# A change to a kernel

A Trainium2 kernel in raw Bass for eight cores. Each change is traced through the code before it is run; then its result is given, and at the end why.

## The inputs

From the reference program:

~~~python
D_MODEL = 1024
BATCH = 16
SEQ = 2048
DEPTH = 1
ATTN_Q_HEADS = 8
ATTN_KV_HEADS = 2
ATTN_HEAD_DIM = 64
WINDOW = 128
REL_BUCKETS = 32
REL_MAX_DIST = 128
DN_HEADS = 4
DN_HEAD_DIM = 128
DN_CONV = 4
DN_CHUNK = 64
D_FF = 2816
FFN_CONV = 3
RMS_EPS = 1e-6
L2_EPS = 1e-6
N_MOD = 6
NEG_INF = -1e30
ATTN_Q_DIM = ATTN_Q_HEADS * ATTN_HEAD_DIM
ATTN_KV_DIM = ATTN_KV_HEADS * ATTN_HEAD_DIM
DN_DIM = DN_HEADS * DN_HEAD_DIM
IN_SPLIT_SIZES = (ATTN_Q_DIM, ATTN_KV_DIM, ATTN_KV_DIM, 3 * DN_DIM, DN_DIM, DN_HEADS, DN_HEADS, D_MODEL, D_MODEL)
IN_DIM = sum(IN_SPLIT_SIZES)
def setup_inputs(seed: int = 0) -> dict:
    key = jax.random.key(seed)
    ks = jax.random.split(key, 22)
    f32 = jnp.float32
    L = DEPTH
    def normal(k, shape, scale):
        return jax.random.normal(k, shape, f32) * scale
    def gain(k, shape):
        return 1.0 + 0.05 * jax.random.normal(k, shape, f32)
    dt = jnp.exp(jax.random.uniform(ks[11], (L, DN_HEADS), f32, math.log(1e-3), math.log(1e-1)))
    return {
        'x': normal(ks[0], (BATCH, SEQ, D_MODEL), 1.0),
        'c': normal(ks[1], (BATCH, D_MODEL), 1.0),
        'ada_w': normal(ks[2], (L, D_MODEL, N_MOD * D_MODEL), 0.5 * D_MODEL ** -0.5),
        'ada_b': normal(ks[3], (L, N_MOD * D_MODEL), 0.02),
        'norm_mix_pre': gain(ks[4], (L, D_MODEL)),
        'norm_mix_post': gain(ks[5], (L, D_MODEL)),
        'norm_ffn_pre': gain(ks[6], (L, D_MODEL)),
        'norm_ffn_post': gain(ks[7], (L, D_MODEL)),
        'w_in': normal(ks[8], (L, D_MODEL, IN_DIM), D_MODEL ** -0.5),
        'dn_conv_w': normal(ks[9], (L, DN_CONV, 3 * DN_DIM), DN_CONV ** -0.5),
        'dn_a_log': jnp.log(jax.random.uniform(ks[10], (L, DN_HEADS), f32, 1.0, 16.0)),
        'dn_dt_bias': dt + jnp.log(-jnp.expm1(-dt)),
        'dn_norm_w': gain(ks[12], (L, DN_HEAD_DIM)),
        'attn_sinks': normal(ks[13], (L, ATTN_Q_HEADS), 1.0),
        'rel_bias': normal(ks[14], (REL_BUCKETS, ATTN_Q_HEADS), 0.5),
        'w_attn_branch': normal(ks[15], (L, ATTN_Q_DIM, D_MODEL), ATTN_Q_DIM ** -0.5),
        'w_dn_branch': normal(ks[16], (L, DN_DIM, D_MODEL), DN_DIM ** -0.5),
        'w_out': normal(ks[17], (L, D_MODEL, D_MODEL), D_MODEL ** -0.5),
        'ffn_w_up': normal(ks[18], (L, D_MODEL, 2 * D_FF), D_MODEL ** -0.5),
        'ffn_conv_w': normal(ks[19], (L, FFN_CONV, 2 * D_FF), FFN_CONV ** -0.5),
        'ffn_w_down': normal(ks[20], (L, D_FF, D_MODEL), D_FF ** -0.5),
    }
~~~

## The kernel

This version passes the check below. Parts that the changes do not touch are left out, as marked.

~~~python
import contextlib
import numpy as np
import concourse.bass as bass
import concourse.mybir as mybir
from concourse.bass_utils import run_bass_kernel_spmd
F32 = mybir.dt.float32
BF16 = mybir.dt.bfloat16
AF = mybir.ActivationFunctionType
ALU = mybir.AluOpType
D = 1024
KC = 8
SEQ = 2048
NSEQ = 2
T = 512
NB = T // 128
NT = SEQ // T
NTILES = NSEQ * NT
DFF = 2816
NPAIR = DFF // 128
RMS_EPS = 1e-6
L2_EPS = 1e-6
BIG = 30000.0
LOGQ = -0.5 * float(np.log(128.0))
AQ, AK, AV, DQ, DK, DV, DZ, DBETA, DA, GA, GD = 0, 512, 640, 768, 1280, 1792, 2304, 2816, 2820, 2824, 3848
V_ADAB, V_NMP, V_NMPOST, V_NFP, V_NFPOST, V_DNC, V_FFC, V_DNW, NV = 0, 48, 56, 64, 72, 80, 128, 260, 261
C_ID, C_U, C_M1S, C_M2, C_J, NCONST = 0, 128, 256, 384, 512, 640
NSLOT = 4
AHEAD = NSLOT - 1
def _t5_bucket(dist):
    dist = np.maximum(dist, 0)
    max_exact = 16
    scaled = np.log(np.maximum(dist, 1).astype(np.float32) / np.float32(max_exact)) / np.float32(np.log(128 / 16))
    large = max_exact + (scaled.astype(np.float32) * np.float32(16)).astype(np.int32)
    large = np.minimum(large, 31)
    return np.where(dist < max_exact, dist, large)
# ... lines 36 to 60 left out
    def __init__(self, sem, marks):
        self.sem = sem
        self.marks = marks
        self.n = 0
    def up(self, mark):
        assert self.marks[self.n % len(self.marks)] == mark, (self.marks, self.n, mark)
        self.n += 1
        return self.sem, 1
    def at(self, mark, rnd=0):
        return self.sem, rnd * len(self.marks) + self.marks.index(mark) + 1
class Met:
    def __init__(self, eng):
        self.eng = eng
        self.seen = {}
    def wait_ge(self, sem, value):
        if self.seen.get(sem.name, 0) < value:
            self.eng.wait_ge(sem, value)
            self.seen[sem.name] = value
def v3(u, a, b):
    return u[:, 0:a * b].rearrange("p (a b) -> p a b", a=a, b=b)
def r4(u):
    return u[:, 0:512].rearrange("p (h i) -> p h i", h=4)
BASE = ["q", "kvg", "dq", "dk", "dv", "z", "wa0", "ga0", "wa1", "ga1", "wd0", "gd0", "wd1", "gd1"]
WO = ["wo0", "wo1"]
UPS = [f"up{j}" for j in range(11)]
DNS = [f"dn{j}" for j in range(6)]
def _ada(v):
    return [f"ada{v}_0", f"ada{v}_1"]
UNITS = [(0, n) for n in _ada(0) + _ada(1) + BASE + _ada(2) + WO + _ada(3) + _ada(4) + UPS + _ada(5) + DNS]
UNITS += [(t, n) for t in range(1, NTILES) for n in BASE + WO + UPS + DNS]
UNIT_NO = {u: i for i, u in enumerate(UNITS)}
DN_PH = 24
# ... lines 93 to 105 left out
MIX = _mix_order()
def build_program():
    nc = bass.Bass("TRN2", target_bir_lowering=False)
    def dram(name, shape, dt=F32, kind="ExternalInput"):
        return nc.dram_tensor(name, list(shape), dt, kind=kind).ap()
# ... lines 111 to 127 left out
    def wv(w, c0, n):
        return w[:, c0:c0 + n].rearrange("(kc p) n -> p kc n", p=128)
# ... lines 130 to 156 left out
    with contextlib.ExitStack() as st:
        def sb(name, n, dt=F32):
            return st.enter_context(nc.sbuf_tensor(name, [128, n], dt))
# ... lines 160 to 187 left out
        wring = [sb(f"wr{i}", 4096, BF16) for i in range(NSLOT)]
        modv = [v3(sb(f"mod{v}", KC * NSEQ), KC, NSEQ) for v in range(6)]
        pn_ss = [sb(f"pnss{i}", 4) for i in range(2)]
        pn_r = [sb(f"pnr{i}", 4) for i in range(2)]
        po_ss = [sb(f"poss{i}", 2) for i in range(2)]
        po_r = [sb(f"por{i}", 1) for i in range(2)]
        den_r = [sb(f"den{i}", 4)[:, :] for i in range(2)]
        gset = sb("gset", 8)
        r0 = sb("r0", 4096)
        ov = sb("ov", 38400, BF16)
        def at_byte(off, n, dt):
            if dt == F32:
                return ov[:, off // 2:off // 2 + 2 * n].bitcast(F32)
            return ov[:, off // 2:off // 2 + n]
        xn = [r0[:, b * 1024:(b + 1) * 1024] for b in range(NB)]
        dF = [[r4(r0[:, (2 * j + i) * 512:(2 * j + i + 1) * 512]) for i in range(2)] for j in range(2)]
        m1 = v3(r0[:, 2048:4096].bitcast(BF16), KC, T)
# ... lines 205 to 213 left out
        bcol = v3(at_byte(28736, 16, F32), NB, 4)
        gtmp = v3(at_byte(28800, 16, F32), NB, 4)
        OV2 = 28928
        NCV = 8
# ... lines 218 to 223 left out
        sg_b = [at_byte(OV2 + 10240 + 2048 * i, 512, F32) for i in range(2)]
# ... lines 225 to 231 left out
        yt1 = [at_byte(OV2 + 4096 * i, D, F32) for i in range(2)]
# ... lines 233 to 243 left out
        ps = [st.enter_context(nc.psum_tensor(f"ps{i}", [128, 512], F32)) for i in range(8)]
        def sem(name):
            return st.enter_context(nc.semaphore(name))
        def sig(name, *marks):
            return Sig(sem(name), list(marks))
# ... lines 249 to 259 left out
        V_ada = sig("v_ada", "c0", "c1", "mod")
        V_gw = sig("v_gw", "gc", *[f"cb{k}" for k in range(8)])
        P_gw = sig("p_gw", "h0", "h1")
        A_gw = sig("a_gw", "h0", "h1")
        V_wc = sig("v_wc", "w")
        G_zero = sig("g_zero", "s", "sb", "hd", "hf")
        A_pn = sig("a_pn", "sq", "sqrt", "x0", "x2")
        V_pn = sig("v_pn", "var", "r", "x1", "x3")
        P_pn = sig("p_pn", *[f"t{k}" for k in range(KC)])
        A_u = sig("a_u", "u0", "u2", "u4", "u6")
        V_u = sig("v_u", "u1", "u3", "u5", "u7")
        P_in = sig("p_in", "q0", "q1", "q2", "q3", "k", "v", "g")
        A_in = sig("a_in", "q0", "q1", "q2", "q3", "k", "beta", "exp", "ln")
        V_in = sig("v_in", "v", "gtmp", "g")
        P_cv = sig("p_cv", "c")
        A_cv = sig("a_cv", "c")
        V_cv = sig("v_cv", "t0", "h0", "t1", "h1", "t2", "h2")
        A_cvs = sig("a_cvs", "s")
        G_cvq = sig("g_cvq", "q")
        P_cvn = sig("p_cvn", "n")
# ... lines 280 to 301 left out
        A_ma = sig("a_ma", "s")
        V_ma = sig("v_ma", "m")
        P_md = sig("p_md", "b", "g")
        A_md = sig("a_md", "s")
        V_md = sig("v_md", "m")
        G_md = sig("g_md", "m")
        P_wo = sig("p_wo", "h0", "h1")
        A_po = sig("a_po", "s0", "s1", "sqrt")
        V_po = sig("v_po", "sum", "var", "r", "y0", "y1")
        G_po = sig("g_po", "x")
        P_up = sig("p_up", "g", "v")
        A_up = sig("a_up", "ga", "g", "t0", "v")
        V_up = sig("v_up", "g0", "g1", "g2", "g3", "v0", "v1")
        G_up = sig("g_up", "v")
        A_ge = sig("a_ge", "g")
# ... lines 317 to 357 left out
        def unit_in(t, n):
            return landed[UNIT_NO[t, n]]
        def slot(t, n):
            return wring[UNIT_NO[t, n] % NSLOT]
        def vc(base, c):
            return vec[:, base + c:base + c + 1]
        def gb_first(t):
            return t % NT == 0
# ... lines 366 to 374 left out
        DWORDER = [(j, fcl) for j in range(6) for fcl in range(min(4, NPAIR - 4 * j))]
        block = st.enter_context(nc.Block())
        @block.tensor
        def _(pe):
            w = Met(pe)
            held = [()] * 8
            def take(b, *freed):
                for s, v in held[b]:
                    w.wait_ge(s, v)
                held[b] = freed
                return ps[b]
            def mm(o, lhsT, rhs, start=True, stop=True):
                return pe.matmul(out=o, lhsT=lhsT, rhs=rhs, start=start, stop=stop)
# ... lines 388 to 419 left out
            def gw(n):
                for hf in range(2):
                    pg = take(hf, A_gw.at(f"h{hf}", n))
                    for k4 in range(4):
                        w.wait_ge(*V_gw.at(f"cb{hf * 4 + k4}", n))
                        i = mm(pg[:, k4 * 128:(k4 + 1) * 128], xn[k4][:, 128 * hf:128 * hf + 128], ident)
                    i.then_inc(*P_gw.up(f"h{hf}"))
            def transposes(m):
                for b in range(NB):
                    w.wait_ge(*(V_pn if b % 2 else A_pn).at(f"x{b}", m))
                for kc in range(KC):
                    p = take(kc % 6, (V_u if kc % 2 else A_u).at(f"u{kc}", m))
                    for b in range(NB):
                        i = pe.transpose(out=p[:, b * 128:(b + 1) * 128], in_=xn[b][:, kc * 128:(kc + 1) * 128], identity=ident)
                    i.then_inc(*P_pn.up(f"t{kc}"))
            def uT_in(m, kc):
                w.wait_ge(*(V_u if kc % 2 else A_u).at(f"u{kc}", m))
            def proj(p, wu, c0, m):
                for kc in range(KC):
                    uT_in(m, kc)
                    i = mm(p[:, :], wu[:, kc, c0:c0 + 128], uT[:, kc, :], kc == 0, kc == KC - 1)
                return i
# ... lines 442 to 475 left out
            def zproj(t):
                w.wait_ge(*unit_in(t, "z"))
                for c in range(4):
                    p = take(c, A_z.at(f"z{c}", t))
                    proj(p, v3(slot(t, "z"), 8, 512), c * 128, 2 * t).then_inc(*P_z.up(f"z{c}"))
            def dn(t, b, ph):
                n = t * NB + b
                j, n = n % 2, n // 2
                S, PD, AD, VD, GD_ = dset[j], P_dn[j], A_dn[j], V_dn[j], G_dn[j]
# ... lines 485 to 523 left out
                elif 5 <= ph < 17:
                    l, half = divmod(ph - 5, 2)
                    l += 1
                    U = S["Ua" if l % 2 else "Ub"]
                    V = S["Va" if l % 2 else "Vb"]
# ... lines 529 to 628 left out
            def merge_d(t):
                for c in range(8):
                    n = t * 8 + c
                    hf, cc = divmod(c, 4)
                    w.wait_ge(*unit_in(t, f"wd{hf}"))
                    if c == 0:
                        for j in range(2):
                            w.wait_ge(*V_dn[j].at("y", (t * NB + 2 + j) // 2))
                    p = take((2 * c) % 6, V_md.at("m", n))
                    wb = v3(slot(t, f"wd{hf}"), 4, 512)
                    for kc in range(4):
                        i = mm(p[:, :], wb[:, kc, cc * 128:(cc + 1) * 128], ydT[:, kc, :], kc == 0, kc == 3)
                    i.then_inc(*P_md.up("b"))
                    w.wait_ge(*unit_in(t, f"gd{hf}"))
                    p = take((2 * c + 1) % 6, A_md.at("s", n))
                    proj(p, v3(slot(t, f"gd{hf}"), 8, 512), cc * 128, 2 * t).then_inc(*P_md.up("g"))
            def wout(t):
                for hf in range(2):
                    w.wait_ge(*unit_in(t, f"wo{hf}"))
                w.wait_ge(*G_md.at("m", t * 8 + 7))
                for b in range(NB):
                    m = (2 * t) * NB + b
                    for hf in range(2):
                        p = take((2 * b + hf) % 6, V_po.at(f"y{hf}", m))
                        wo = v3(slot(t, f"wo{hf}"), 8, 512)
                        for kc in range(KC):
                            i = mm(p[:, :], mT[:, kc, b * 128:(b + 1) * 128], wo[:, kc, :], kc == 0, kc == KC - 1)
                        i.then_inc(*P_wo.up(f"h{hf}"))
            def up(t):
                for pr in range(NPAIR):
                    n = t * NPAIR + pr
                    jj, pp = divmod(pr, 2)
                    w.wait_ge(*unit_in(t, f"up{jj}"))
                    wu = slot(t, f"up{jj}")[:, :].rearrange("p (kc two n) -> p kc two n", kc=8, two=2, n=256)
                    for two in range(2):
                        p = take((2 * pr + two) % 6, V_up.at("v0" if two else "g2", n))
                        proj(p, wu[:, :, two, :], pp * 128, 2 * t + 1).then_inc(*P_up.up("gv"[two]))
# ... lines 666 to 713 left out
        def _(act):
            w = Met(act)
            def copy(o, i, **kw):
                return act.activation(out=o, in_=i, func=AF.Copy, **kw)
            def fn(o, i, f, **kw):
                return act.activation(out=o, in_=i, func=f, **kw)
            def gw(n):
                g = g2w if n % 2 else g1w
                if n >= 2:
                    w.wait_ge(*V_po.at("y1", NTILES * NB - 1 if n % 2 == 0 and False else ((n // 2) * 2 * NT - (2 if n % 2 == 0 else 1)) * NB + 3))
                for hf in range(2):
                    w.wait_ge(*P_gw.at(f"h{hf}", n))
                    copy(g[:, hf * 512:(hf + 1) * 512], ps[hf][:, :]).then_inc(*A_gw.up(f"h{hf}"))
            def part1(m):
                xt = xh[(m // 2) % 2]
                if m % 2 == 0:
                    w.wait_ge(d_x[(m // 2) % 2], 16 * (m // 4 + 1))
                for b in range(NB):
                    if m % 2:
                        w.wait_ge(*G_po.at("x", (m - 1) * NB + b))
                    i = fn(xn[b][:, 0:512].bitcast(BF16), xt[:, b, :], AF.Square, accum_out=pn_ss[m % 2][:, b:b + 1])
                i.then_inc(*A_pn.up("sq"))
                w.wait_ge(*V_pn.at("var", m))
                fn(pn_r[m % 2][:, :], pn_r[m % 2][:, :], AF.Sqrt).then_inc(*A_pn.up("sqrt"))
                w.wait_ge(*V_pn.at("r", m))
                w.wait_ge(*A_pn.at("sq", m))
                for b in (0, 2):
                    copy(xn[b], xt[:, b, :], scale=pn_r[m % 2][:, b:b + 1]).then_inc(*A_pn.up(f"x{b}"))
            def part2(m):
                wcol, sh = (w2s, 3) if m % 2 else (w1s, 0)
                s = m // 2 // NT
                w.wait_ge(*V_wc.at("w", 2 * s + m % 2))
                for kc in (0, 2, 4, 6):
                    w.wait_ge(*P_pn.at(f"t{kc}", m))
                    fn(uT[:, kc, :], ps[kc % 6][:, :], AF.Identity, bias=modv[sh][:, kc, s:s + 1], scale=wcol[:, kc:kc + 1]).then_inc(*A_u.up(f"u{kc}"))
            def first_in(t):
                for c in range(4):
                    w.wait_ge(*P_in.at(f"q{c}", t))
                    copy(qT[:, c, :], ps[c][:, :], scale=0.125).then_inc(*A_in.up(f"q{c}"))
                w.wait_ge(*P_in.at("k", t))
                if t > 0:
                    w.wait_ge(*G_hal.at("k", t - 1))
                copy(kT[:, 128:128 + T], ps[4][:, :]).then_inc(*A_in.up("k"))
                w.wait_ge(*P_in.at("g", t))
                pg = ps[0][:, 0:NB * 8].rearrange("p (b c) -> p b c", c=8)
                fn(bcol, pg[:, :, 0:4], AF.Sigmoid).then_inc(*A_in.up("beta"))
                w.wait_ge(*V_in.at("gtmp", t))
                fn(gtmp, gtmp, AF.Exp).then_inc(*A_in.up("exp"))
                w.wait_ge(*A_in.at("exp", t))
                fn(gtmp, gtmp, AF.Ln, bias=1.0).then_inc(*A_in.up("ln"))
            def conv(t):
                if t > 0:
                    w.wait_ge(*G_po.at("x", (2 * t - 1) * NB + 3))
                for rnd in range(cv_rounds):
                    for c in (2 * (rnd - 4), 2 * (rnd - 4) + 1):
                        if 0 <= c < 8:
                            w.wait_ge(*A_cvl.at("l", t * 8 + c))
                            fn(cv_acc[c % NCV], cv_acc[c % NCV], AF.Exp, scale=-0.5, bias=(LOGQ if c < 4 else 0.0)).then_inc(*A_cve.up("e"))
                    for c in (2 * (rnd - 3), 2 * (rnd - 3) + 1):
                        if 0 <= c < 8:
                            w.wait_ge(*P_cvn.at("n", t * 8 + c))
                            w.wait_ge(*A_cvs.at("s", t * 12 + c))
                            fn(cv_acc[c % NCV], ps[4 + c % 2][:, :], AF.Ln, bias=L2_EPS).then_inc(*A_cvl.up("l"))
                    for c in (2 * (rnd - 2), 2 * (rnd - 2) + 1):
                        if 0 <= c < 12:
                            w.wait_ge(*V_cv.at("h2", t * 12 + c))
                            o = cv_sl[c % NCV] if c < 8 else dvT[:, c - 8, :]
                            fn(o, cv_acc[c % NCV], AF.Silu).then_inc(*A_cvs.up("s"))
                    for c in (2 * rnd, 2 * rnd + 1):
                        if c < 12:
# ... lines 784 to 789 left out
            def zproj(t):
                for c in range(4):
                    w.wait_ge(*P_z.at(f"z{c}", t))
                    fn(szT[:, c, :], ps[c][:, :], AF.Silu).then_inc(*A_z.up(f"z{c}"))
            def dn(t, b, ph):
                g = t * NB + b
                j, n = g % 2, g // 2
                S, PD, AD, VD, GD_ = dset[j], P_dn[j], A_dn[j], V_dn[j], G_dn[j]
# ... lines 798 to 831 left out
                elif ph == 20:
                    w.wait_ge(*VD.at("st", n))
                    copy(Sbf[(g + 1) % 2], Sst).then_inc(*AD.up("sbf"))
                    w.wait_ge(*PD.at("o", n))
                    fn(S["A"], r4(b1), AF.Square).then_inc(*AD.up("sq"))
                elif ph == 21:
                    w.wait_ge(*PD.at("ss", n))
                    fn(F0, r4(b1), AF.Ln, scale=1.0 / 128.0, bias=RMS_EPS).then_inc(*AD.up("ln"))
                elif ph == 22:
                    w.wait_ge(*AD.at("ln", n))
                    fn(F0, F0, AF.Exp, scale=-0.5).then_inc(*AD.up("exp"))
            def attn(t, b, ph):
                g = t * NB + b
                kbs = [1] if gb_first(t) and b == 0 else [0, 1]
                if ph < 2:
                    for kb in kbs:
                        s = sc_no[t, b, ph, kb]
                        w.wait_ge(*V_sc.at("s", s))
                        fn(pt_b[s % 4], r4(sc_b[s % 2]), AF.Exp).then_inc(*A_sc.up("p"))
                elif ph == 3:
                    w.wait_ge(*P_at.at("t", g))
                    copy(yaT[:, :, b * 128:(b + 1) * 128], r4(ps[4][:, :].bitcast(BF16))).then_inc(*A_at.up("t"))
            def merge_a(t, c, ph):
                n = t * 8 + c
                if ph == 0:
                    w.wait_ge(*P_ma.at("g", n))
                    if c >= 2:
                        w.wait_ge(*V_ma.at("m", n - 2))
                    fn(sg_b[c % 2], ps[4][:, :], AF.Sigmoid).then_inc(*A_ma.up("s"))
            def merge_d(t):
                for c in range(8):
                    n = t * 8 + c
                    w.wait_ge(*P_md.at("g", n))
                    if c < 2:
                        w.wait_ge(*V_ma.at("m", t * 8 + 6 + c))
                    else:
                        w.wait_ge(*G_md.at("m", n - 2))
                    fn(sg_b[c % 2], ps[(2 * c + 1) % 6][:, :], AF.Sigmoid).then_inc(*A_md.up("s"))
            def postnorm(q, banks, jk):
                for b in range(NB):
                    m = q * NB + b
                    for hf in range(2):
                        if banks is None:
                            w.wait_ge(*P_wo.at(f"h{hf}", (q // 2) * NB + b))
                            p = ps[(2 * b + hf) % 6]
                        else:
                            i8 = 2 * b + hf
                            w.wait_ge(*(P_dw.at(f"b{i8}", q // 2) if i8 < 7 else P_dwu.at("u", (q // 2) * 6 + 5)))
                            p = ps[i8]
                        if m > 0:
                            w.wait_ge(*A_po.at(f"s{hf}", m - 1))
                        if m > 1:
                            w.wait_ge(*V_po.at("sum", m - 2))
                        fn(jk[hf], p[:, :], AF.Square, accum_out=po_ss[m % 2][:, hf:hf + 1]).then_inc(*A_po.up(f"s{hf}"))
                    w.wait_ge(*V_po.at("var", m))
                    fn(po_r[m % 2][:, :], po_r[m % 2][:, :], AF.Sqrt).then_inc(*A_po.up("sqrt"))
            def up(t):
                for rnd in range(NPAIR + 2):
                    pr = rnd - 2
                    if pr >= 0:
                        n = t * NPAIR + pr
                        w.wait_ge(*V_up.at("g3", n))
                        fn(ffa[pr % 4][0], ffa[pr % 4][0], AF.Gelu_apprx_tanh).then_inc(*A_ge.up("g"))
                    pr = rnd
                    if pr < NPAIR:
                        n = t * NPAIR + pr
                        j = pr % 4
                        if pr >= 4:
                            w.wait_ge(*G_hid.at("h", n - 4))
                        w.wait_ge(*P_up.at("g", n))
                        p = ps[(2 * pr) % 6]
                        copy(ffa[j][0], p[:, :], scale=vc(V_FFC, 2 * 44 + pr)).then_inc(*A_up.up("ga"))
                        copy(hff[(t + 1) % 2][:, pr, :], p[:, T - 2:T]).then_inc(*A_up.up("g"))
                        ch = NPAIR + pr
                        w.wait_ge(*P_up.at("v", n))
                        p = ps[(2 * pr + 1) % 6]
                        copy(ffa[j][1], p[:, :], scale=vc(V_FFC, 2 * 44 + ch))
                        copy(hff[(t + 1) % 2][:, ch, :], p[:, T - 2:T])
                        if t > 0:
                            w.wait_ge(*A_up.at("v", n - NPAIR))
                        if gb_first(t):
                            w.wait_ge(*G_zero.at("hf", t // NT))
                        copy(fft[j][:, 0:1], hff[t % 2][:, ch, 1:2], scale=vc(V_FFC, 44 + ch)).then_inc(*A_up.up("t0"))
                        copy(fft[j][:, 1:T], p[:, 0:T - 1], scale=vc(V_FFC, 44 + ch)).then_inc(*A_up.up("v"))
            w.wait_ge(d_set[3], 16)
            fn(cact[:, :], cact[:, :], AF.Silu).then_inc(*A_set.up("cact"))
# ... lines 918 to 948 left out
        def _(dve):
            w = Met(dve)
            def tt(o, a, b, op):
                return dve.tensor_tensor(out=o, in0=a, in1=b, op=op)
            def ts(o, a, s1, op0, s2=None, op1=None):
                if op1 is None:
                    return dve.tensor_scalar(out=o, in0=a, scalar1=s1, scalar2=s2, op0=op0)
                return dve.tensor_scalar(out=o, in0=a, scalar1=s1, scalar2=s2, op0=op0, op1=op1)
            def stt(o, a, s, b, op0, op1):
                return dve.scalar_tensor_tensor(out=o, in0=a, scalar=s, in1=b, op0=op0, op1=op1)
            def cp(o, i):
                return dve.tensor_copy(out=o, in_=i)
            def ada_vec(v):
                for part in range(2):
                    w.wait_ge(*P_ada.at(f"r{part}", v))
                    cp(rows[part][0:NSEQ, :], ps[1 + part][0:NSEQ, :]).then_inc(*V_ada.up(f"c{part}"))
                w.wait_ge(*P_ada.at("t1", v))
                if v == 0:
                    w.wait_ge(d_set[1], 16)
                tt(modv[v], v3(ps[0], KC, NSEQ), vec[:, V_ADAB + 8 * v:V_ADAB + 8 * v + 8].unsqueeze(2).to_broadcast([128, KC, NSEQ]), ALU.add).then_inc(*V_ada.up("mod"))
            def gw(n):
                gv, vb = (5, V_NFPOST) if n % 2 else (2, V_NMPOST)
# ... lines 971 to 981 left out
            def wcol(n):
                s = n // 2
                wd, sv, vb = (w2s, 4, V_NFP) if n % 2 else (w1s, 1, V_NMP)
                w.wait_ge(*V_ada.at("mod", sv))
                if n >= 2:
                    w.wait_ge(*A_u.at("u6", 2 * NT * s - 2 + n % 2))
                    w.wait_ge(*V_u.at("u7", 2 * NT * s - 2 + n % 2))
                stt(wd[:, :], modv[sv][:, :, s], 1.0, vec[:, vb:vb + 8], ALU.add, ALU.mult).then_inc(*V_wc.up("w"))
            def part1(m):
                xt = xh[(m // 2) % 2]
                r = pn_r[m % 2][:, :]
                w.wait_ge(*A_pn.at("sq", m))
                ts(r, pn_ss[m % 2][:, :], 1.0 / D, ALU.mult, RMS_EPS, ALU.add).then_inc(*V_pn.up("var"))
                w.wait_ge(*A_pn.at("sqrt", m))
                dve.reciprocal(out=r, in_=r).then_inc(*V_pn.up("r"))
                w.wait_ge(*V_pn.at("r", m))
                for b in (1, 3):
                    ts(xn[b], xt[:, b, :], r[:, b:b + 1], ALU.mult).then_inc(*V_pn.up(f"x{b}"))
            def part2(m):
                wcl, sh = (w2s, 3) if m % 2 else (w1s, 0)
                s = m // 2 // NT
                w.wait_ge(*V_wc.at("w", 2 * s + m % 2))
                w.wait_ge(*V_ada.at("mod", sh))
                for kc in (1, 3, 5, 7):
                    w.wait_ge(*P_pn.at(f"t{kc}", m))
                    ts(uT[:, kc, :], ps[kc % 6][:, :], wcl[:, kc:kc + 1], ALU.mult, modv[sh][:, kc, s:s + 1], ALU.add).then_inc(*V_u.up(f"u{kc}"))
            def first_in(t):
                w.wait_ge(*P_in.at("v", t))
                if t > 0:
                    w.wait_ge(*G_hal.at("v", t - 1))
                cp(vaug[:, 1:NB + 1, :, 0:64], ps[5][:, :].rearrange("p (b k d) -> p b k d", b=NB, k=2)).then_inc(*V_in.up("v"))
                w.wait_ge(*A_in.at("beta", t))
                pg = ps[0][:, 0:NB * 8].rearrange("p (b c) -> p b c", c=8)
                tt(gtmp, pg[:, :, 4:8], rowb[:, 4:8].unsqueeze(1).to_broadcast([128, NB, 4]), ALU.add).then_inc(*V_in.up("gtmp"))
                w.wait_ge(*A_in.at("ln", t))
                w.wait_ge(*V_set.at("nea"))
                tt(gcol, gtmp, nea.unsqueeze(1).to_broadcast([128, NB, 4]), ALU.mult).then_inc(*V_in.up("g"))
            def conv(t):
                if gb_first(t):
                    w.wait_ge(*G_zero.at("hd", t // NT))
                for rnd in range(cv_rounds):
# ... lines 1023 to 1027 left out
                    for c in (2 * rnd, 2 * rnd + 1):
                        if c < 12:
# ... lines 1030 to 1032 left out
                            for jt in range(3):
                                sh = 3 - jt
                                wj = vc(V_DNC, jt * 12 + c)
                                if jt:
                                    w.wait_ge(*V_cv.at(f"h{jt - 1}", n))
                                stt(acc[:, sh:T], p[:, 0:T - sh], wj, acc[:, sh:T], ALU.mult, ALU.add).then_inc(*V_cv.up(f"t{jt}"))
                                stt(acc[:, 0:sh], hold[:, 3 - sh:3], wj, acc[:, 0:sh], ALU.mult, ALU.add).then_inc(*V_cv.up(f"h{jt}"))
            def dn(t, b, ph):
                g = t * NB + b
                j, n = g % 2, g // 2
                S, PD, AD, VD, GD_ = dset[j], P_dn[j], A_dn[j], V_dn[j], G_dn[j]
# ... lines 1044 to 1114 left out
            def attn(t, b, ph):
                g = t * NB + b
                kbs = [1] if gb_first(t) and b == 0 else [0, 1]
                if ph < 2:
                    for kb in kbs:
                        s = sc_no[t, b, ph, kb]
                        w.wait_ge(*P_sc.at("s", s))
                        if s > 1:
                            w.wait_ge(*A_sc.at("p", s - 2))
                        tt(r4(sc_b[s % 2]), r4(ps[4 + s % 2]), biasT[kb][:, 4 * ph:4 * ph + 4, :], ALU.add).then_inc(*V_sc.up("s"))
                elif ph == 2:
                    if g > 1:
                        w.wait_ge(*P_at.at("t", g - 2))
                    for kv in range(2):
# ... lines 1129 to 1131 left out
                        if g:
                            w.wait_ge(*V_av.at(f"y{kv}", g - 1))
                        tt(den, pov[:, :, 64], esink[:, 4 * kv:4 * kv + 4], ALU.add).then_inc(*V_av.up(f"d{kv}"))
                        w.wait_ge(*V_av.at(f"d{kv}", g))
                        dve.reciprocal(out=den, in_=den).then_inc(*V_av.up(f"r{kv}"))
                        w.wait_ge(*V_av.at(f"r{kv}", g))
                        tt(yat_b[g % 2][:, kv * 256:(kv + 1) * 256].rearrange("p (g d) -> p g d", d=64), pov[:, :, 0:64],
                           den.unsqueeze(2).to_broadcast([128, 4, 64]), ALU.mult).then_inc(*V_av.up(f"y{kv}"))
            def merge_a(t, c, ph):
                n = t * 8 + c
                if ph == 1:
                    w.wait_ge(*A_ma.at("s", n))
                    w.wait_ge(*P_ma.at("b", n))
                    tt(m1[:, c, :], ps[5][:, :], sg_b[c % 2], ALU.mult).then_inc(*V_ma.up("m"))
            def merge_d(t):
                for c in range(8):
                    n = t * 8 + c
                    w.wait_ge(*P_md.at("b", n))
                    w.wait_ge(*A_md.at("s", n))
                    tt(sg_b[c % 2], ps[(2 * c) % 6][:, :], sg_b[c % 2], ALU.mult).then_inc(*V_md.up("m"))
            def postnorm(q, down, yt, g):
                if not down:
                    w.wait_ge(*A_gw.at("h1", 2 * (q // 2 // NT)))
                    w.wait_ge(*G_md.at("m", (q // 2) * 8 + 7))
                else:
                    w.wait_ge(*A_gw.at("h1", 2 * (q // 2 // NT) + 1))
                for b in range(NB):
                    m = q * NB + b
                    r = po_r[m % 2][:, :]
                    w.wait_ge(*A_po.at("s1", m))
                    if m > 1:
                        w.wait_ge(*V_po.at("y1", m - 2))
                    tt(r, po_ss[m % 2][:, 0:1], po_ss[m % 2][:, 1:2], ALU.add).then_inc(*V_po.up("sum"))
                    w.wait_ge(*V_po.at("sum", m))
                    ts(r, r, 1.0 / D, ALU.mult, RMS_EPS, ALU.add).then_inc(*V_po.up("var"))
                    w.wait_ge(*A_po.at("sqrt", m))
                    dve.reciprocal(out=r, in_=r).then_inc(*V_po.up("r"))
                    w.wait_ge(*V_po.at("r", m))
                    if b >= 2:
                        w.wait_ge(*G_po.at("x", m - 2))
                    for hf in range(2):
                        p = ps[2 * b + hf] if down else ps[(2 * b + hf) % 6]
                        stt(yt[b % 2][:, hf * 512:(hf + 1) * 512], p[:, :], r[:, 0:1], g[:, hf * 512:(hf + 1) * 512], ALU.mult, ALU.mult).then_inc(*V_po.up(f"y{hf}"))
            def up(t):
                if gb_first(t):
                    w.wait_ge(*G_zero.at("hf", t // NT))
                for pr in range(NPAIR):
                    n = t * NPAIR + pr
                    j = pr % 4
                    for two in range(2):
                        ch = two * NPAIR + pr
                        w.wait_ge(*A_up.at("gv"[two], n))
                        acc, hold, p = ffa[j][two], hff[t % 2][:, ch, :], ps[(2 * pr + two) % 6]
                        for jt in range(2 - two):
                            sh = 2 - jt
                            wc = vc(V_FFC, jt * 44 + ch)
                            if jt:
                                w.wait_ge(*V_up.at("g1", n))
                            stt(acc[:, sh:T], p[:, 0:T - sh], wc, acc[:, sh:T], ALU.mult, ALU.add).then_inc(*V_up.up("gv"[two] + str(2 * jt)))
                            stt(acc[:, 0:sh], hold[:, 2 - sh:2], wc, acc[:, 0:sh], ALU.mult, ALU.add).then_inc(*V_up.up("gv"[two] + str(2 * jt + 1)))
            w.wait_ge(d_set[0], 16)
            cp(identb, ident).then_inc(*V_set.up("ident"))
            dve.memset(ap=onesb, constant=1.0).then_inc(*V_set.up("ones"))
            dve.memset(ap=vaug[:, :, :, 64:66], constant=1.0).then_inc(*V_set.up("vones"))
            w.wait_ge(*A_set.at("nea"))
            ts(nea, nea, -1.0, ALU.mult).then_inc(*V_set.up("nea"))
# ... lines 1198 to 1249 left out
        def _(pool):
            w = Met(pool)
            nxt = [0]
            def tt(o, a, b, op):
                return pool.tensor_tensor(out=o, in0=a, in1=b, op=op)
            def load(upto):
                while nxt[0] < min(upto, len(UNITS)) and UNITS[nxt[0]][0] == 0:
                    u = nxt[0]
                    sl = wring[u % NSLOT]
                    if u >= NSLOT:
                        w.wait_ge(*unit_done(u - NSLOT))
                        if backed[u - NSLOT]:
                            w.wait_ge(d_back[u % NSLOT], backed[u - NSLOT])
                    for f, src in unit_src[UNITS[u][1]]:
                        pool.dma_start(out=f(sl), in_=src).then_inc(d_cast[u % NSLOT], 16)
                    nxt[0] += 1
            def acquire(t, n):
                if t == 0:
                    load(UNIT_NO[t, n] + 1 + AHEAD)
# ... lines 1269 to 1281 left out
            def conv(t):
                for rnd in range(cv_rounds):
                    for c in (2 * (rnd - 2), 2 * (rnd - 2) + 1):
                        if 0 <= c < 8:
                            w.wait_ge(*A_cvs.at("s", t * 12 + c))
                            tt(cv_sq[c % NCV], cv_sl[c % NCV], cv_sl[c % NCV], ALU.mult).then_inc(*G_cvq.up("q"))
                    for c in (2 * rnd, 2 * rnd + 1):
                        if c < 12 and c % 4 == 0:
                            acquire(t, ("dq", "dk", "dv")[c // 4])
            def dn(t, b, ph):
                g = t * NB + b
                j, n = g % 2, g // 2
                S, PD, AD, VD, GD_ = dset[j], P_dn[j], A_dn[j], V_dn[j], G_dn[j]
                gc, ngc, egc, tail, glb, nbeta = [S["sm"][:, 4 * i:4 * i + 4] for i in range(6)]
                def masked(l):
                    return tt(S[f"Al{l % 2}"], S["A"], mk[:, l, :].unsqueeze(1).to_broadcast([128, 4, 128]), ALU.mult)
# ... lines 1298 to 1307 left out
                elif ph == 4:
                    w.wait_ge(*GD_.at("al0", n))
                    tt(S["Ua"], S["Al0"], identb.unsqueeze(1).to_broadcast([128, 4, 128]), ALU.add).then_inc(*GD_.up("U0"))
                    masked(1).then_inc(*GD_.up("al1"))
                elif 5 <= ph < 15 and (ph - 5) % 2 == 0:
# ... lines 1313 to 1319 left out
            def halo(t):
                w.wait_ge(*P_av.at("o1", t * NB + 3))
                pool.tensor_copy(out=kT[:, 0:128], in_=kT[:, T:T + 128]).then_inc(*G_hal.up("k"))
                pool.tensor_copy(out=vaug[:, 0, :, 0:64], in_=vaug[:, NB, :, 0:64]).then_inc(*G_hal.up("v"))
            def merge_d(t):
                for c in range(8):
                    n = t * 8 + c
                    if c % 4 == 0:
                        acquire(t, f"wd{c // 4}")
                    w.wait_ge(*V_md.at("m", n))
                    tt(mT[:, c, :], sg_b[c % 2], m1[:, c, :], ALU.add).then_inc(*G_md.up("m"))
            def postnorm(q, yt):
                xt = xh[(q // 2) % 2]
                for b in range(NB):
                    w.wait_ge(*V_po.at("y1", q * NB + b))
                    tt(xt[:, b, :], xt[:, b, :], yt[b % 2], ALU.add).then_inc(*G_po.up("x"))
            def up(t):
                for rnd in range(NPAIR + 2):
                    pr = rnd - 2
                    if pr >= 0:
                        n = t * NPAIR + pr
                        w.wait_ge(*A_ge.at("g", n))
                        w.wait_ge(*G_up.at("v", n))
                        tt(hidT[:, pr, :], ffa[pr % 4][0], ffa[pr % 4][1], ALU.mult).then_inc(*G_hid.up("h"))
                    if rnd < NPAIR:
                        n = t * NPAIR + rnd
                        if rnd % 2 == 0:
                            acquire(t, f"up{rnd // 2}")
                        w.wait_ge(*V_up.at("v1", n))
                        w.wait_ge(*A_up.at("v", n))
                        j = rnd % 4
                        tt(ffa[j][1], ffa[j][1], fft[j], ALU.add).then_inc(*G_up.up("v"))
            for v in range(2):
                for nm in _ada(v):
                    acquire(0, nm)
            for t in range(NTILES):
                if gb_first(t):
                    zero(t // NT)
                acquire(t, "q")
# ... lines 1359 to 1367 left out
                        acquire(t, f"wa{i // 4}")
                merge_d(t)
                if t == 0:
                    for nm in _ada(2):
                        acquire(0, nm)
                acquire(t, "wo0")
                acquire(t, "wo1")
                postnorm(2 * t, yt1)
                if t == 0:
                    for nm in _ada(3) + _ada(4):
                        acquire(0, nm)
                up(t)
                if t == 0:
                    for nm in _ada(5):
                        acquire(0, nm)
                for nm in DNS:
                    acquire(t, nm)
                postnorm(2 * t + 1, yt2)
        @block.sync
        def _(sp):
            w = Met(sp)
            nxt = [0]
            def load_x(t):
                s, ti = divmod(t, NT)
                if t >= 2:
                    w.wait_ge(d_o[t % 2], 16 * (t // 2))
                sp.dma_start(out=xh[t % 2], in_=x[s, ti * T:(ti + 1) * T, :].rearrange("(b p) d -> p b d", p=128)).then_inc(d_x[t % 2], 16)
            def load(upto):
                while nxt[0] < min(upto, len(UNITS)):
                    u = nxt[0]
                    t, n = UNITS[u]
                    sl, q = wring[u % NSLOT], u % NSLOT
                    ln = unit_len.get(n, 4096)
                    if t == 0:
                        if n[:3] != "ada":
                            w.wait_ge(*landed[u])
                            sp.dma_start(out=wsc[n][:, 0:ln], in_=sl[:, 0:ln]).then_inc(d_back[q], 16)
                    else:
                        w.wait_ge(*unit_done(u - NSLOT))
                        if backed[u - NSLOT]:
                            w.wait_ge(d_back[q], backed[u - NSLOT])
                        if t == 1:
                            u0 = UNIT_NO[0, n]
                            w.wait_ge(d_back[u0 % NSLOT], backed[u0])
                        sp.dma_start(out=sl[:, 0:ln], in_=wsc[n][:, 0:ln]).then_inc(d_w[q], 16)
                    nxt[0] += 1
# ... lines 1414 to 1439 left out
_CACHE = {}
# ... lines 1441 to 1486 left out
~~~

## The check

Each version is built for the chip and then run in the instruction-level simulator with its race detector on. The run must end, and the outputs must be finite and agree with the reference within bounds. A version can fail by a data race, a semaphore race, a deadlock, NaN or inf, wrong values, a read of memory that it has not written, or a refusal by the build. The simulator fills memory that was never written with NaN and refuses most reads of bytes that still belong to an earlier tile.

## Change 1, to the kernel above

~~~diff
--- before.py
+++ after.py
@@ -191,6 +191,7 @@
         pn_r = [sb(f"pnr{i}", 4) for i in range(2)]
         po_ss = [sb(f"poss{i}", 2) for i in range(2)]
         po_r = [sb(f"por{i}", 1) for i in range(2)]
+        mhalf = sb("mhalf", 4)[:, :]
         den_r = [sb(f"den{i}", 4)[:, :] for i in range(2)]
         gset = sb("gset", 8)
         r0 = sb("r0", 4096)
@@ -263,14 +264,17 @@
         A_gw = sig("a_gw", "h0", "h1")
         V_wc = sig("v_wc", "w")
         G_zero = sig("g_zero", "s", "sb", "hd", "hf")
-        A_pn = sig("a_pn", "sq", "sqrt", "x0", "x2")
-        V_pn = sig("v_pn", "var", "r", "x1", "x3")
+        A_pn = sig("a_pn", "sq", "x0", "x2")
+        V_pn = sig("v_pn", "var", "x1", "x3")
+        G_pn = sig("g_pn", "r")
+        G_pr = sig("g_pr", "r")
+        G_half = sig("g_half", "h")
         P_pn = sig("p_pn", *[f"t{k}" for k in range(KC)])
         A_u = sig("a_u", "u0", "u2", "u4", "u6")
         V_u = sig("v_u", "u1", "u3", "u5", "u7")
         P_in = sig("p_in", "q0", "q1", "q2", "q3", "k", "v", "g")
         A_in = sig("a_in", "q0", "q1", "q2", "q3", "k", "beta", "exp", "ln")
-        V_in = sig("v_in", "v", "gtmp", "g")
+        V_in = sig("v_in", "v", "beta", "gtmp", "g")
         P_cv = sig("p_cv", "c")
         A_cv = sig("a_cv", "c")
         V_cv = sig("v_cv", "t0", "h0", "t1", "h1", "t2", "h2")
@@ -306,8 +310,8 @@
         V_md = sig("v_md", "m")
         G_md = sig("g_md", "m")
         P_wo = sig("p_wo", "h0", "h1")
-        A_po = sig("a_po", "s0", "s1", "sqrt")
-        V_po = sig("v_po", "sum", "var", "r", "y0", "y1")
+        A_po = sig("a_po", "s0", "s1")
+        V_po = sig("v_po", "sum", "var", "y0", "y1")
         G_po = sig("g_po", "x")
         P_up = sig("p_up", "g", "v")
         A_up = sig("a_up", "ga", "g", "t0", "v")
@@ -733,9 +737,7 @@
                         w.wait_ge(*G_po.at("x", (m - 1) * NB + b))
                     i = fn(xn[b][:, 0:512].bitcast(BF16), xt[:, b, :], AF.Square, accum_out=pn_ss[m % 2][:, b:b + 1])
                 i.then_inc(*A_pn.up("sq"))
-                w.wait_ge(*V_pn.at("var", m))
-                fn(pn_r[m % 2][:, :], pn_r[m % 2][:, :], AF.Sqrt).then_inc(*A_pn.up("sqrt"))
-                w.wait_ge(*V_pn.at("r", m))
+                w.wait_ge(*G_pn.at("r", m))
                 w.wait_ge(*A_pn.at("sq", m))
                 for b in (0, 2):
                     copy(xn[b], xt[:, b, :], scale=pn_r[m % 2][:, b:b + 1]).then_inc(*A_pn.up(f"x{b}"))
@@ -756,7 +758,7 @@
                 copy(kT[:, 128:128 + T], ps[4][:, :]).then_inc(*A_in.up("k"))
                 w.wait_ge(*P_in.at("g", t))
                 pg = ps[0][:, 0:NB * 8].rearrange("p (b c) -> p b c", c=8)
-                fn(bcol, pg[:, :, 0:4], AF.Sigmoid).then_inc(*A_in.up("beta"))
+                fn(bcol, pg[:, :, 0:4], AF.Tanh, scale=0.5).then_inc(*A_in.up("beta"))
                 w.wait_ge(*V_in.at("gtmp", t))
                 fn(gtmp, gtmp, AF.Exp).then_inc(*A_in.up("exp"))
                 w.wait_ge(*A_in.at("exp", t))
@@ -857,7 +859,7 @@
                     w.wait_ge(*P_ma.at("g", n))
                     if c >= 2:
                         w.wait_ge(*V_ma.at("m", n - 2))
-                    fn(sg_b[c % 2], ps[4][:, :], AF.Sigmoid).then_inc(*A_ma.up("s"))
+                    fn(sg_b[c % 2], ps[4][:, :], AF.Tanh, scale=0.5).then_inc(*A_ma.up("s"))
             def merge_d(t):
                 for c in range(8):
                     n = t * 8 + c
@@ -866,7 +868,7 @@
                         w.wait_ge(*V_ma.at("m", t * 8 + 6 + c))
                     else:
                         w.wait_ge(*G_md.at("m", n - 2))
-                    fn(sg_b[c % 2], ps[(2 * c + 1) % 6][:, :], AF.Sigmoid).then_inc(*A_md.up("s"))
+                    fn(sg_b[c % 2], ps[(2 * c + 1) % 6][:, :], AF.Tanh, scale=0.5).then_inc(*A_md.up("s"))
             def postnorm(q, banks, jk):
                 for b in range(NB):
                     m = q * NB + b
@@ -883,8 +885,6 @@
                         if m > 1:
                             w.wait_ge(*V_po.at("sum", m - 2))
                         fn(jk[hf], p[:, :], AF.Square, accum_out=po_ss[m % 2][:, hf:hf + 1]).then_inc(*A_po.up(f"s{hf}"))
-                    w.wait_ge(*V_po.at("var", m))
-                    fn(po_r[m % 2][:, :], po_r[m % 2][:, :], AF.Sqrt).then_inc(*A_po.up("sqrt"))
             def up(t):
                 for rnd in range(NPAIR + 2):
                     pr = rnd - 2
@@ -992,9 +992,7 @@
                 r = pn_r[m % 2][:, :]
                 w.wait_ge(*A_pn.at("sq", m))
                 ts(r, pn_ss[m % 2][:, :], 1.0 / D, ALU.mult, RMS_EPS, ALU.add).then_inc(*V_pn.up("var"))
-                w.wait_ge(*A_pn.at("sqrt", m))
-                dve.reciprocal(out=r, in_=r).then_inc(*V_pn.up("r"))
-                w.wait_ge(*V_pn.at("r", m))
+                w.wait_ge(*G_pn.at("r", m))
                 for b in (1, 3):
                     ts(xn[b], xt[:, b, :], r[:, b:b + 1], ALU.mult).then_inc(*V_pn.up(f"x{b}"))
             def part2(m):
@@ -1012,6 +1010,7 @@
                 cp(vaug[:, 1:NB + 1, :, 0:64], ps[5][:, :].rearrange("p (b k d) -> p b k d", b=NB, k=2)).then_inc(*V_in.up("v"))
                 w.wait_ge(*A_in.at("beta", t))
                 pg = ps[0][:, 0:NB * 8].rearrange("p (b c) -> p b c", c=8)
+                ts(bcol, bcol, 0.5, ALU.mult, 0.5, ALU.add).then_inc(*V_in.up("beta"))
                 tt(gtmp, pg[:, :, 4:8], rowb[:, 4:8].unsqueeze(1).to_broadcast([128, NB, 4]), ALU.add).then_inc(*V_in.up("gtmp"))
                 w.wait_ge(*A_in.at("ln", t))
                 w.wait_ge(*V_set.at("nea"))
@@ -1142,13 +1141,13 @@
                 if ph == 1:
                     w.wait_ge(*A_ma.at("s", n))
                     w.wait_ge(*P_ma.at("b", n))
-                    tt(m1[:, c, :], ps[5][:, :], sg_b[c % 2], ALU.mult).then_inc(*V_ma.up("m"))
+                    stt(m1[:, c, :], sg_b[c % 2], 1.0, ps[5][:, :], ALU.add, ALU.mult).then_inc(*V_ma.up("m"))
             def merge_d(t):
                 for c in range(8):
                     n = t * 8 + c
                     w.wait_ge(*P_md.at("b", n))
                     w.wait_ge(*A_md.at("s", n))
-                    tt(sg_b[c % 2], ps[(2 * c) % 6][:, :], sg_b[c % 2], ALU.mult).then_inc(*V_md.up("m"))
+                    stt(sg_b[c % 2], sg_b[c % 2], 1.0, ps[(2 * c) % 6][:, :], ALU.add, ALU.mult).then_inc(*V_md.up("m"))
             def postnorm(q, down, yt, g):
                 if not down:
                     w.wait_ge(*A_gw.at("h1", 2 * (q // 2 // NT)))
@@ -1163,10 +1162,8 @@
                         w.wait_ge(*V_po.at("y1", m - 2))
                     tt(r, po_ss[m % 2][:, 0:1], po_ss[m % 2][:, 1:2], ALU.add).then_inc(*V_po.up("sum"))
                     w.wait_ge(*V_po.at("sum", m))
-                    ts(r, r, 1.0 / D, ALU.mult, RMS_EPS, ALU.add).then_inc(*V_po.up("var"))
-                    w.wait_ge(*A_po.at("sqrt", m))
-                    dve.reciprocal(out=r, in_=r).then_inc(*V_po.up("r"))
-                    w.wait_ge(*V_po.at("r", m))
+                    ts(r, r, 1.0 / D, ALU.mult, RMS_EPS if down else 4 * RMS_EPS, ALU.add).then_inc(*V_po.up("var"))
+                    w.wait_ge(*G_pr.at("r", m))
                     if b >= 2:
                         w.wait_ge(*G_po.at("x", m - 2))
                     for hf in range(2):
@@ -1328,9 +1325,19 @@
                         acquire(t, f"wd{c // 4}")
                     w.wait_ge(*V_md.at("m", n))
                     tt(mT[:, c, :], sg_b[c % 2], m1[:, c, :], ALU.add).then_inc(*G_md.up("m"))
+            def rstd_pre(m):
+                w.wait_ge(*V_pn.at("var", m))
+                w.wait_ge(*G_half.at("h"))
+                tt(pn_r[m % 2][:, :], pn_r[m % 2][:, :], mhalf, ALU.pow).then_inc(*G_pn.up("r"))
+            def rstd_post(m):
+                w.wait_ge(*V_po.at("var", m))
+                tt(po_r[m % 2][:, :], po_r[m % 2][:, :], mhalf[:, 0:1], ALU.pow).then_inc(*G_pr.up("r"))
             def postnorm(q, yt):
                 xt = xh[(q // 2) % 2]
+                rstd_post(q * NB)
                 for b in range(NB):
+                    if b + 1 < NB:
+                        rstd_post(q * NB + b + 1)
                     w.wait_ge(*V_po.at("y1", q * NB + b))
                     tt(xt[:, b, :], xt[:, b, :], yt[b % 2], ALU.add).then_inc(*G_po.up("x"))
             def up(t):
@@ -1349,6 +1356,9 @@
                         w.wait_ge(*A_up.at("v", n))
                         j = rnd % 4
                         tt(ffa[j][1], ffa[j][1], fft[j], ALU.add).then_inc(*G_up.up("v"))
+            pool.memset(ap=mhalf, constant=-0.5).then_inc(*G_half.up("h"))
+            load(NSLOT)
+            rstd_pre(0)
             for v in range(2):
                 for nm in _ada(v):
                     acquire(0, nm)
@@ -1373,6 +1383,7 @@
                 acquire(t, "wo0")
                 acquire(t, "wo1")
                 postnorm(2 * t, yt1)
+                rstd_pre(2 * t + 1)
                 if t == 0:
                     for nm in _ada(3) + _ada(4):
                         acquire(0, nm)
@@ -1380,6 +1391,8 @@
                 if t == 0:
                     for nm in _ada(5):
                         acquire(0, nm)
+                if t + 1 < NTILES:
+                    rstd_pre(2 * t + 2)
                 for nm in DNS:
                     acquire(t, nm)
                 postnorm(2 * t + 1, yt2)
~~~

### Trace

1. The diff in order.
 - `mhalf`: new SBUF tensor, 4 F32, 16 bytes per partition.
 - Sigs: `A_pn` loses `sqrt`; `V_pn` loses `r`; `G_pn`, `G_pr`, `G_half` are new; `V_in` gains `beta`; `A_po` loses `sqrt`; `V_po` loses `r`.
 - ACT `part1`: square root removed, waits on `G_pn`.
 - ACT `first_in`, `merge_a`, `merge_d`: `Sigmoid` becomes `Tanh` with scale 0.5, into `bcol` and `sg_b`.
 - ACT `postnorm`: wait on `var` and the square root removed.
 - DVE `part1`: reciprocal removed, waits on `G_pn`.
 - DVE `first_in`: in-place `ts` on `bcol`.
 - DVE merges: `stt` with add 1.0, then multiply.
 - DVE `postnorm`: `4 * RMS_EPS` on the mix side, waits on `G_pr`.
 - Pool: `rstd_pre`, `rstd_post`, a memset, `load(NSLOT)`, and four calling places.

2. Space and semaphores. The growth is 16 bytes, or slightly more with padding, and three semaphores. The totals cannot be formed from the printed lines. Nothing indicates pressure of that size.

3. Who writes `mhalf` before its first read? `pool.memset(ap=mhalf, constant=-0.5).then_inc(*G_half.up("h"))` covers all four columns. `rstd_pre(0)` waits on `G_half.at("h")`, value 1, before the first pow. `rstd_post` carries no such wait, but it is later on the same queue, and the same `Met` has already passed value 1. This closes.

4. Legality of the pow. The operands are `pn_r` `[128,4]` and `mhalf` `[128,4]`, then `po_r` `[128,1]` and `mhalf[:, 0:1]`. All are F32 in SBUF, so the rule that GPSIMD cannot reach PSUM is kept. The Trainium skill does not say whether pow is allowed as a GpSimd `tensor_tensor` operation. Its arguments are positive, a mean square plus epsilon, so the result is finite: x to the power -0.5 is the removed square root and reciprocal.

5. Mark order against `Sig.up`. ACT `part1` raises `sq`, `x0`, `x2`: three marks, matching. DVE `part1` raises `var`, `x1`, `x3`: matching. DVE `postnorm` raises `sum`, `var`, `y0`, `y1`: matching. ACT `postnorm` raises `s0`, `s1`. DVE `first_in` raises `v`, `beta`, `gtmp`, `g`. Waits by name recompute their values: `V_po.at("y1", 0)` is now 4 and `V_in.at("g", 0)` is 4. No printed line still names `sqrt` or the old `r`.

6. Does `pn_r` have a race? For m=0, DVE writes it and raises `var` to 1; Pool waits for 1, overwrites it and raises `G_pn` to 1; ACT and DVE wait for 1 and read it. At m=2 the same buffer returns. ACT's `sq` for m=2 follows its x0 and x2 for m=0 on a strict FIFO, and DVE waits on that `sq` before rewriting. ACT's rewrite of `pn_ss` at m=2 formerly relied on its own wait for `var`. It now follows `G_pn` 1, which Pool raises only after `var` 1. That chain still orders it.

7. Does `po_r` have a race? For m=0: `sum`, own wait, `var`, Pool pow, `G_pr` 1, then y0 and y1. For m=2 DVE waits `V_po.at("y1", 0)` before `sum`, and has already met `G_pr` 1. `po_ss` is protected by ACT's remaining `V_po.at("sum", m - 2)`. The junk writes keep `A_po.at(f"s{hf}", m - 1)`. This closes.

8. Can the postnorm queues lock? Pool order within a pass is post0, post1, x0, post2, x1, post3, x2, x3. Post1 needs `var` of block 1, which follows y1 of block 0 and so only post0. Post2 needs `var` of block 2, after y1 of block 1, which has no `G_po` wait. DVE block 2 waits for x0, already ahead of post2 on Pool. Post3 needs y1 of block 2, hence x0 and post2. DVE block 3 waits for x1, ahead of post3. No cycle, at q=0 or at the last q=15.

9. Waits lost with ACT's removed block: `V_po.at("var", m)`. Does later ACT work depend on it? Odd `part1` still waits `G_po.at("x", ...)` for each block. `conv(t)` still waits `G_po.at("x", (2 * t - 1) * NB + 3)`. `gw` for n>=2 waits `V_po` `y1`. Bank reuse on PE still goes through `V_po` y marks by name.

10. Values of the gates. tanh(x/2)+1 equals 2·sigmoid(x). `m1` is doubled, and the `merge_d` product in `sg_b` is doubled, so `mT` and the `wout` result are doubled. The mean square becomes 4v; with 4·eps added the root is 2·sqrt(v+eps), and r halves the doubled value. The down pass keeps plain eps, since its input is not scaled. `bcol` gets 0.5·t+0.5, the exact sigmoid.

11. Operand rules for the new `stt`. `merge_a` has one PSUM input, `ps[5]`, and `sg_b` in SBUF; `merge_d` likewise with bank `(2*c)%6`. At most one PSUM tensor is kept, and the in-place output has identical addressing. `sg_b` is rewritten by ACT only after `V_ma` m or `G_md` m as before.

12. Are readers of `bcol` ordered after the DVE rescale? The readers lie in omitted `dn` lines. A reader behind `V_in.at("g", t)` is after `beta`, since that count includes it. A reader relying only on `A_in` would not be. The `dn` lines cannot be inspected, so this remains open.

13. Startup order on Pool. `load(NSLOT)` issues units 0 to 3, namely ada0_0, ada0_1, ada1_0, ada1_1, without any wait. So even if `ada_vec(0)` and `ada_vec(1)` precede `part1(0)` on DVE, their weights are present while Pool sits in `rstd_pre(0)`.

14. `rstd_pre(2t+1)` at t=0 stands before the acquires of ada3 and ada4. `acquire(0, "wo1")` loads through three units past it: ada3_0, ada3_1, ada4_0. ada4_1 stays unloaded until Pool continues. If DVE or ACT ran `ada_vec(4)` ahead of `part1(1)`, a cycle would form; with `part1(1)` first there is none. The main DVE and ACT sequences are omitted. For a middle tile, such as t=3, Pool loads nothing and the question vanishes.

15. `rstd_pre(2t+2)` stands between `up` and the down `postnorm`. It needs `part1` of the next tile to come before the down postnorm on ACT and DVE. Printed support: an even `part1` reads the other `xh` buffer and before its squares waits only `d_x`, so it does not need the current tile's result. At t=0 `acquire` of ada5_1 has already loaded dn0 to dn2. At t=7 the guard `t + 1 < NTILES` skips it, so counts for m=0 to 15 match. The exact position again lies in omitted lines.

16. Weighing. No fault follows from the printed lines; arithmetic, mark counts and buffer handovers agree. The riskiest new access is Pool's in-place pow on `pn_r`, closed by `w.wait_ge(*V_pn.at("var", m))` and the readers' `G_pn` waits. The residual risks are the queue positions in steps 14 and 15, which would end in a deadlock, then the `bcol` readers. The forecast is a pass.

Verdict before the run: it passes the check (chance of passing: 72 in 100).

### Result

The version deadlocked.

~~~text
DeadlockException: Deadlock detected!
simulate(): machine quiescent with 5 timeline(s) still parked — deadlock:
  Core 0: PE waits for DVE, DVE waits for PL, PL waits for PE.
  Core 0: PE is stuck at I-1546 (EventSemaphore, just before kernel.py:391): v_po (Sem182) is 2 and must be >= 3. DVE I-23292 (TensorScalarPtr, kernel.py:958) would add 1, but comes 1 instruction after I-23291, where DVE is stuck; 253 more instructions would add to it.
  Core 0: DVE is stuck at I-23291 (EventSemaphore, just before kernel.py:958): g_pr (Sem138) is 0 and must be >= 1. PL I-29805 (TensorTensor, kernel.py:1251) would add 1, but comes 4 instructions after I-29801, where PL is stuck; 63 more instructions would add to it.
  Core 0: PL is stuck at I-29801 (EventSemaphore, just before kernel.py:1261): p_wo (Sem180) is 6 and must be >= 7. PE I-1554 (Matmult, kernel.py:391) would add 1, but comes 8 instructions after I-1546, where PE is stuck; 57 more instructions would add to it.
  Core 0: ACT is stuck at I-17164 (EventSemaphore, just before kernel.py:723): p_wo (Sem180) is 6 and must be >= 7. PE I-1554 (Matmult, kernel.py:391) would add 1, but comes 8 instructions after I-1546, where PE is stuck; 57 more instructions would add to it.
  Core 0: SP is stuck at I-32025 (EventSemaphore, just before kernel.py:1417): d_cast2 (Sem119) is 96 and must be >= 128. PL I-29823 (DMACopy, kernel.py:1261) would add 16, but comes 22 instructions after I-29801, where PL is stuck; 7 more instructions would add to it.
~~~

## Trying a fix

PE has raised `p_wo` to 6 in `wout(0)`, blocks 0 to 2. Block 3's first half takes bank 0 again and needs `V_po` 3, the y0 of m=0. DVE holds that behind `g_pr` 1, raised by `rstd_post(0)`. Pool stops earlier: `acquire(t, "wo1")` at t=0 loads `ada4_0`, unit 24, into the slot of `wo0`, unit 20, so it waits for block 3's first half, `p_wo` 7. That acquire was harmless until the change made y0 need Pool. A repair can let `rstd_post(0)` run before that wait; delaying the acquire past the mix `postnorm` does so, since both wo units are loaded already. Step 14's spot likely has the same weakness: acquiring `ada3_0` before `rstd_pre` loads `ada4_1` and needs only `p_wo` 8 from PE.

~~~diff
--- before.py
+++ after.py
@@ -1382,6 +1382,8 @@
                         acquire(0, nm)
                 acquire(t, "wo0")
+                postnorm(2 * t, yt1)
                 acquire(t, "wo1")
-                postnorm(2 * t, yt1)
+                if t == 0:
+                    acquire(0, "ada3_0")
                 rstd_pre(2 * t + 1)
                 if t == 0:
~~~

`acquire(t, "wo0")` waits only for `ada2_1`, so Pool then reaches `rstd_post(0)`, y0 frees bank 0 and `p_wo` reaches 7 and 8. All of ada3 and ada4 is loaded before `rstd_pre(1)`, whichever of `part1(1)` and `ada_vec(4)` comes first. No count or space changes. The remaining risks are the place of the next tile's `part1` against the down `postnorm`, and the hidden readers of `bcol`; a pass is likelier than not. Chance of passing: 73 in 100.

The patched version failed with a data race.

~~~text
RaceCondition: Single-core race (core 0)
WRITE(r0) without proper synchronization with prior op WRITE(r0) which is Activation instruction #220, but this WRITE is only synchronized with Activation instructions through #219.
Prior Instruction I-17167 : ACT Activation out=[dt.bfloat16@r0_set:[[8192, 128], [1, 512]], dt.float32@poss1_set:[[2, 128], [1, 1]]] in=[dt.float32@ps0_set:[[512, 128], [1, 512]], 0, 1, 0] func=ActivationFunctionType.Square  update:S[a_po]++1
Current Instruction I-17172 : ACT Activation out=[dt.bfloat16@r0_set:[[8192, 128], [1, 1024]], dt.float32@pnss1_set:[[4, 128], [1, 1]]] in=[dt.float32@xh0_set:[[4096, 128], [1, 1024]], 0, 1, 0] func=ActivationFunctionType.Square 
~~~

### A second try, on top of the first

The first fault is gone: the run is past that deadlock and shows a race which it hid. I-17167 is ACT's Square of `ps0` into r0 with `poss1`, so block 3's first half in the mix `postnorm`. I-17172, into `pnss1`, is the first Square of `part1(1)`, with the junk output `xn[0]`, also in r0. Same-engine order does not count between these two ACT writes. Before the change ACT waited for block 3's `var`, which DVE computes after `s1`; step 9 lists that lost wait but trusts `G_po`. For b=0 `part1(1)` waits only for x of m=0. One `var` wait for the last block, at the end of ACT's `postnorm`, orders all its squares before whatever follows, after the down pass too, where the buffers after it are likely shared.

~~~diff
--- before.py
+++ after.py
@@ -886,4 +886,5 @@
                             w.wait_ge(*V_po.at("sum", m - 2))
                         fn(jk[hf], p[:, :], AF.Square, accum_out=po_ss[m % 2][:, hf:hf + 1]).then_inc(*A_po.up(f"s{hf}"))
+                w.wait_ge(*V_po.at("var", q * NB + NB - 1))
             def up(t):
                 for rnd in range(NPAIR + 2):
~~~

Block 3's `var` follows DVE's wait for its `s1`, so every postnorm Square is finished before ACT goes on, as in the kernel above. The new wait needs only DVE and Pool work that asks nothing further of ACT, so no cycle arises, and no count changes. Still open are the position of `part1(2)` against the down pass, the hidden readers of `bcol` and the pow's precision. Chance of passing: 77 in 100.

The patched version passed the check.

The pass confirms that both faults are gone; nothing here ran on a chip. The patch cures them and keeps the change. It gives up loading `ada4_0` before the mix `postnorm`. Waiting for `var` is more order than the squares need, since ACT's own `s1` of block 3 would do. The early acquire of `ada3_0`, and the wait's use after the down pass, rest on guesses at left-out lines, and neither was tested alone.

## Why change 1 failed

The deciding rule comes from the code: each queue issues in program order, so an acquire that waits on a ring slot also holds the Pool work behind it. Before the change ACT's square root and DVE's reciprocal led to `y0` without Pool. A chip would hang too; the Trainium skill names an unsatisfiable set of semaphore waits. The race's rule in the check: two ACT writes that overlap in bytes must be ordered by a wait, direct or through another engine, or by an explicit drain; being on one engine does not order them.

The trace in hindsight. Step 14 counted correctly that `acquire(0, "wo1")` loads through `ada4_0`, but treated the loads as issuing freely. It did not apply `w.wait_ge(*unit_done(u - NSLOT))` to unit 24.

Step 8 said "No cycle", but started Pool's order at `rstd_post(0)`. It left out the acquire ahead of it and PE's bank wait. Steps 14 to 16 placed the residual deadlock risk at `rstd_pre`, while the cycle closed earlier. Step 16's "No fault follows from the printed lines" is also false: apart from the body of `unit_done`, whose value the message gives, and the calls of `wout` on PE and `postnorm` on DVE, every line of the cycle is printed.

Step 14's suspected cycle through `ada4_1` was never reached. The patched version removes that possibility by acquiring `ada3_0` before `rstd_pre(2 * t + 1)`; whether it would have struck is not run.

Step 9 listed the lost wait on `var` but took `G_po` as its replacement. The run after the first try showed the race that this left between block 3's square and the first square of `part1(1)`. The step never asked which block each `G_po` wait covers, nor whether `jk` and `xn` share bytes; `jk` is not printed, and the message names `r0` for both. Step 7's "This closes" is too wide for the junk writes as well: `A_po.at(f"s{hf}", m - 1)` orders them against each other within `postnorm`, but does not order block 3's against the `part1` that follows.

To carry over. When work that other engines wait on moves to a queue that also loads a weight ring ahead, take each load placed before it, find the unit whose slot it reuses, and check that finishing that unit does not need the moved work. When a wait goes away with the work it served, list the earlier writes that it also ordered, those of its own engine included.
